# A change to a kernel

A Trainium2 kernel in Tile. Each change is traced through the code before it is run; then its result is given, and at the end why.

## The inputs

From the reference program:

~~~python
D_MODEL = 2048
BATCH = 1
SEQ = 256
DEPTH = 1
DEC_BATCH = 1
DEC_SEQ = 256
PAST_LEN = 128
GRID_W = 64
HEAD_DIM = 128
NA_HEADS = 8
DN_HEADS = 8
NA_WIDTH = NA_HEADS * HEAD_DIM
DN_WIDTH = DN_HEADS * HEAD_DIM
MIX_WIDTH = NA_WIDTH + DN_WIDTH
NA_ROWS_MAX = 8
NA_COLS = 16
CONV_K = 5
CHUNK = 64
D_FF = -(-8 * D_MODEL // (3 * 256)) * 256
RMS_EPS = 1e-6
L2_EPS = 1e-6
OFF_NA = 0
OFF_DN = OFF_NA + 3 * NA_WIDTH
OFF_Z = OFF_DN + 3 * DN_WIDTH
OFF_B = OFF_Z + DN_WIDTH
OFF_A = OFF_B + 2 * DN_HEADS
IN_COLS = OFF_A + 2 * DN_HEADS
kernel_name = "hybrid_na_gdn_encoder"
_drawn_inputs = setup_inputs
def setup_inputs(seed: int = 0) -> dict:
    key = jax.random.key(seed)
    ks = jax.random.split(key, 16)
    f32 = jnp.float32
    nrm = lambda k, shape, fan_in: jax.random.normal(k, shape, f32) * (fan_in ** -0.5)
    gain = lambda k, shape: 1.0 + 0.02 * jax.random.normal(k, shape, f32)
    dt = jnp.exp(jax.random.uniform(ks[7], (DEPTH, 2, DN_HEADS), f32,
                                    math.log(1e-3), math.log(1e-1)))
    return {
        "x_prompt": jax.random.normal(ks[0], (BATCH, SEQ, D_MODEL), f32),
        "x_sample": jax.random.normal(ks[1], (DEC_BATCH, DEC_SEQ, D_MODEL), f32),
        "norm_mix_w": gain(ks[2], (DEPTH, D_MODEL)),
        "w_in": nrm(ks[3], (DEPTH, D_MODEL, IN_COLS), D_MODEL),
        "na_rpb": 0.02 * jax.random.normal(ks[4], (DEPTH, NA_HEADS, 2 * NA_ROWS_MAX - 1, 2 * NA_COLS - 1), f32),
        "dn_conv_w": nrm(ks[5], (DEPTH, CONV_K, 3 * DN_WIDTH), CONV_K),
        "dn_A_log": jnp.log(jax.random.uniform(ks[6], (DEPTH, 2, DN_HEADS), f32, 1.0, 16.0)),
        "dn_dt_bias": dt + jnp.log(-jnp.expm1(-dt)),
        "dn_norm_w": gain(ks[8], (DEPTH, HEAD_DIM)),
        "w_out": nrm(ks[9], (DEPTH, MIX_WIDTH, D_MODEL), MIX_WIDTH),
        "norm_ffn_w": gain(ks[10], (DEPTH, D_MODEL)),
        "w_gate": nrm(ks[11], (DEPTH, D_MODEL, D_FF), D_MODEL),
        "w_up": nrm(ks[12], (DEPTH, D_MODEL, D_FF), D_MODEL),
        "w_down": nrm(ks[13], (DEPTH, D_FF, D_MODEL), D_FF),
        "final_norm_w": gain(ks[14], (D_MODEL,)),
    }
def setup_inputs(seed=0):
    import zlib
    import numpy as np
    out = dict(_drawn_inputs(seed))
    spreads = {}
    factors = {'norm_mix_w': 3.866,
     'na_rpb': 45.881,
     'dn_norm_w': 6.195,
     'norm_ffn_w': 11.796,
     'final_norm_w': 7.759}
    for name, (base, spread) in spreads.items():
        noise = np.random.default_rng([zlib.crc32(name.encode()), seed]).standard_normal(out[name].shape)
        drawn = base * np.exp(spread * noise) if base else spread * noise
        out[name] = __import__('jax').numpy.asarray(drawn.astype(out[name].dtype))
    for name, factor in factors.items():
        out[name] = (out[name] * factor).astype(out[name].dtype)
    return out
~~~

## The kernel

This version passes the check below. Parts that the changes do not touch are left out, as marked.

~~~python
from contextlib import ExitStack
import concourse.bass as bass
import concourse.tile as tile
from concourse import mybir
from concourse.masks import make_identity
from concourse._compat import with_exitstack
F32 = mybir.dt.float32
F32R = mybir.dt.float32r
BF16 = mybir.dt.bfloat16
I32 = mybir.dt.int32
AF = mybir.ActivationFunctionType
ALU = mybir.AluOpType
AX = mybir.AxisListType
PSUM = bass.MemoryType.PSUM
DRAM = bass.MemoryType.DRAM
P = 128
T = 512
D = 2048
KT = D // P
H = 8
NB = 2
L = 256
C = 64
FF = 5632
NFF = FF // P
SEG = 4
NSEG = NFF // SEG
NPAIR = NFF // 2
GROUP = 8
NGROUP = 2
SEG0 = NGROUP * GROUP // 2
FIRST_SEG, MID_SEG, LAST_SEG = 9, 8, 10
EPS = 1e-6
QSCALE = 128 ** -0.5
BLK = 16
AHEAD = 120
NA_START = 5
NA_GAP = 13
PV_GAP = 5
KQ_START = 20
KQ_GAP = 8
CORE_START = 2
S_GAP = 3
R_GAP = 3
LANE_START = 4
N_GAP = 2
FIN_GAPS = (2, 5, 5, 7)
LANE_WORK = 1800
RSTD_AT = 2
GATE_START = 8
OPEN_AT = 0
HALF, BAND = 32, 40
WARM = 26
ROW_FACTORS = 24
DECAY_HEAD = 3
Q = 16
def r32(ap):
    return ap.bitcast(F32)
@with_exitstack
def hybrid_encoder(ctx: ExitStack, tc: tile.TileContext, xT, w_in, w_ba, w_out, w_gate,
# ... lines 61 to 64 left out
    tt = nc.vector.tensor_tensor
    ts = nc.vector.tensor_scalar
    stt = nc.vector.scalar_tensor_tensor
    pin = tc.keep_in_program_order
    def mm(*a, **k):
        pin(nc.tensor.matmul(*a, **k))
    def transpose(*a):
        pin(nc.tensor.transpose(*a))
    cons = ctx.enter_context(tc.tile_pool(name="cons", bufs=1, side="left"))
    wp = ctx.enter_context(tc.tile_pool(name="wp", bufs=2, side="left"))
    cp_cm = tc.tile_pool(name="cp", bufs=1, side="right")
    cp = cp_cm.__enter__()
    xp_cm = tc.tile_pool(name="xp", bufs=1, side="left")
    xp = xp_cm.__enter__()
    dp = ctx.enter_context(tc.tile_pool(name="dp", bufs=1, space=DRAM))
    pg = ctx.enter_context(tc.tile_pool(name="pg", bufs=3, space=PSUM))
    nwm = cons.tile([P, KT], F32, name="nwm")
    nc.scalar.dma_start(nwm, nw_mix)
    ones_r = cons.tile([P, P], F32R, name="ones")
    ones = r32(ones_r)
    nc.vector.memset(ones, 1.0)
    ident = cons.tile([P, P], F32, name="ident")
    make_identity(nc, ident)
    epsc = cons.tile([P, 1], F32, name="epsc")
    nc.vector.memset(epsc, EPS)
    nwf = cons.tile([P, KT], F32, name="nwf")
    nc.gpsimd.dma_start(nwf, nw_ffn)
    nwl = cons.tile([P, KT], F32, name="nwl")
    nc.gpsimd.dma_start(nwl, nw_fin)
    cw = cons.tile([P, 24, 5], F32, name="cw")
    nc.gpsimd.dma_start(cw, conv_w)
    lpar = cons.tile([P, 2], F32, name="lpar")
    nc.gpsimd.dma_start(lpar, lane_par)
    rcol = cons.tile([P, 4], F32, name="rcol")
    dnw = cons.tile([P, 1], F32, name="dnw")
    nc.gpsimd.dma_start(dnw, dn_nw)
    s_ba = dp.tile([4, 32, T], F32, name="s_ba")
    s_rstd = dp.tile([1, T], F32, name="s_rstd")
    s_qq = dp.tile([4, H, NB, C], F32, name="s_qq")
    s_kq = dp.tile([H, P, 4, 4, C], F32, name="s_kq")
    s_gram = dp.tile([4, H * NB, C, 2, C], F32, name="s_gram")
    s_uq = dp.tile([8, H * NB, C, 2, C], F32, name="s_uq")
    s_na = dp.tile([H, P, T], F32, name="s_na")
    s_h1 = dp.tile([KT, P, T], F32, name="s_h1")
    s_h2 = dp.tile([KT, P, T], F32, name="s_h2")
    s_act = [dp.tile([GROUP, P, 5 * L], F32, name=f"s_act{i}") for i in range(NGROUP)]
    s_act += [dp.tile([2, P, 4 * L], F32, name=f"s_act{i}") for i in (MID_SEG, FIRST_SEG, LAST_SEG)]
    def act_rows(p):
        if p < NGROUP * GROUP:
            return s_act[p // GROUP], p % GROUP
        return s_act[NGROUP + p // 2 - MID_SEG], p % 2
    def split(hi, lo, src, scale=None):
        if scale is None:
            act(out=hi, in_=src, func=AF.Copy)
            tt(lo, src, r32(hi), ALU.subtract)
        else:
            act(out=hi, in_=src, func=AF.Copy, scale=scale)
            stt(lo, src, scale, r32(hi), ALU.mult, ALU.subtract)
    def load_w(src, shape):
        raw = wp.tile([P] + shape, F32, tag="raw", bufs=3, name="w_raw")
        nc.sync.dma_start(raw, src)
        hi = wp.tile([P] + shape, F32R, tag="hi", bufs=3, name="w_hi")
        lo = wp.tile([P] + shape, F32R, tag="lo", bufs=3, name="w_lo")
        with tc.high_priority(offset=AHEAD):
            split(hi, lo, raw)
        return hi, lo
    def mm3(ps, wh, wl, xh, xl, start, stop):
        mm(ps, wh, xh, start=start, stop=False)
        mm(ps, wh, xl, start=False, stop=False)
        mm(ps, wl, xh, start=False, stop=stop)
    def newton_rsqrt(out, x, pool):
        a = pool.tile(list(x.shape), F32, tag="nw", bufs=2, name="nw")
        ai, oi = a.bitcast(I32), out.bitcast(I32)
        ts(ai, x.bitcast(I32), 1, None, ALU.logical_shift_right)
        ts(oi, ai, -1, 0x5f3759df, ALU.mult, ALU.add)
        for _ in range(3):
            stt(a, out, -0.5, x, ALU.mult, ALU.mult)
            tt(a, a, out, ALU.mult)
            stt(out, a, 1.5, out, ALU.add, ALU.mult)
# ... lines 144 to 146 left out
    def advance(queue):
        while queue:
            try:
                next(queue[0])
                return
            except StopIteration:
                queue.pop(0)
    def pump():
        advance(chains)
        advance(side)
    LEVEL, DONE = "level", "done"
    def together(*gens):
        gens = list(gens)
        while gens:
            turn = gens[:]
            while turn:
                said = [(g, next(g, DONE)) for g in turn]
                gens = [g for g in gens if (g, DONE) not in said]
                turn = [g for g, v in said if v == LEVEL]
            if gens:
                yield
    def pause(n):
        for _ in range(n):
            yield
    def half_gemm(ps, src, xs, start, stop, every=2):
        advance(vector_work)
        wh, wl = load_w(src, [8, P])
        for k in range(8):
            mm3(ps, wh[:, k], wl[:, k], xs[k][0], xs[k][1],
                start and k == 0, stop and k == 7)
            if k % every == every - 1:
                pump()
    def col_tile(src, xs):
        ps = pg.tile([P, T], F32, tag="g", name="ps_g")
        half_gemm(ps, src[0], xs[:8], True, False)
        half_gemm(ps, src[1], xs[8:], False, True)
        return ps
    def rstd_bcast(ssq_ps, out, pool, bufs=2, tag="sq"):
        sd = pool.tile([P, T], F32, tag=tag, bufs=bufs, name="sd")
        act(out=sd, in_=ssq_ps, func=AF.Sqrt, scale=1.0 / D, bias=epsc)
        for i in range(0, T, P):
            nc.vector.reciprocal(out[:, i:i + P], sd[:, i:i + P])
    xhi = [xp.tile([P, 8, T], F32R, tag=f"x{i}", name=f"xhi{i}") for i in range(2)]
    xlo = [xp.tile([P, 8, T], F32R, tag=f"x{i + 2}", name=f"xlo{i}") for i in range(2)]
    xs = [(xhi[k // 8][:, k % 8], xlo[k // 8][:, k % 8]) for k in range(KT)]
    wk_cm = tc.tile_pool(name="wk", bufs=1, side="left", reuse_waits="tile")
    wk = wk_cm.__enter__()
    psm = ctx.enter_context(tc.tile_pool(name="psm", bufs=3, space=PSUM))
    pso = ctx.enter_context(tc.tile_pool(name="pso", bufs=1, space=PSUM))
    def sm_tile():
        return psm.tile([P, T], F32, tag="s", name="ps_s")
    kkq = cp.tile([P, C, 2, C], F32, tag="c", name="kkq")
    rstd = wk.tile([P, T], F32, tag="rstd", name="rstd")
    ini_cm = tc.tile_pool(name="ini", bufs=1, side="right", reuse_waits="tile")
    ini = ini_cm.__enter__()
    xr = [ini.tile([P, 2, T], F32, tag=f"xr{j}", name="x_raw") for j in range(8)]
    ba_raw = ini.tile([P, KT, 32], F32, tag="bar", name="ba_raw")
    baw = ini.tile([P, KT, 32], F32, tag="baw", name="ba_w")
    k0w = {}
    def split_x(k):
        x, w = xr[k // 2][:, k % 2], nwm[:, k:k + 1]
        pin(act(out=xs[k][0], in_=x, func=AF.Copy, scale=w))
        stt(xs[k][1], x, w, r32(xs[k][0]), ALU.mult, ALU.subtract)
# ... lines 210 to 213 left out
    def load_first(c, k):
        if k % 8 == 0:
            pool, bufs = (ini, 1) if (c, k) == (1, 8) else (wp, 3)
            k0w[c, k // 8] = [pool.tile([P, 8, P], dt, tag=tag, bufs=bufs, name="w_" + tag)
                              for tag, dt in (("hi", F32R), ("lo", F32R), ("raw", F32))]
        hi, lo, raw = [t[:, k % 8:k % 8 + 4] for t in k0w[c, k // 8]]
        nc.sync.dma_start(raw, w_in[c, k // 8][:, k % 8:k % 8 + 4])
        pin(act(out=hi, in_=raw, func=AF.Copy))
        tt(lo, raw, r32(hi), ALU.subtract)
# ... lines 223 to 237 left out
    def square_sum():
        acc = ini.tile([P, T], F32, tag="acc", name="ssq_acc")
        for k in range(KT):
            sq = acc if k == 0 else ini.tile([P, T], F32, tag="sq", bufs=2, name="x_sq")
            pin(act(out=sq, in_=xr[k // 2][:, k % 2], func=AF.Square))
            if k:
                tt(acc, acc, sq, ALU.add)
        parts = [ini.tile([P, T], F32R, tag="sq", bufs=2, name="ssq_" + nm) for nm in ("hi", "lo")]
        split(*parts, acc)
        return parts
    def column_sums(ps, parts):
        for i, part in enumerate(parts):
            mm(ps, ones_r, part, start=(i == 0), stop=(i == 1))
    def token_rstd(parts):
        ps = sm_tile()
        column_sums(ps, parts)
        rstd_bcast(ps, rstd, ini)
        ini_cm.__exit__(None, None, None)
    def evac(ps, tag, bufs=1, pool=None):
        t = (pool or wk).tile([P, T], F32, tag=tag, bufs=bufs, name="ev_" + tag)
        pin(tt(t, ps, rstd, ALU.mult))
        return t
    ps_ba = pso.tile([P, T], F32, tag="o0", name="ps_ba")
    def ba_gemm(ks):
        for k in ks:
            g = k % 4 * 32
            mm(ps_ba[g:g + 32], baw[:, k], xr[k // 2][:, k % 2], start=(k < 4), stop=(k >= KT - 4),
               skip_group_check=True)
    ps_k0, ps_q0 = [pg.tile([P, T], F32, tag="g", name="ps_g") for _ in range(2)]
# ... lines 267 to 272 left out
    ps_k1 = pg.tile([P, T], F32, tag="g", name="ps_g")
# ... lines 274 to 284 left out
    ba = wk.tile([P, T], F32, tag="xi", bufs=2, name="ba")
# ... lines 286 to 289 left out
    POS = ((0, 3), (1, 2))
    half = (slice(0, 64), slice(64, 128))
    def ranged(ap, pp):
        a = ap.rearrange("p (b c t) -> p b c t", b=NB, c=4)
        return a[:, :, 0:4:3] if pp == 0 else a[:, :, 1:3]
    def conv_silu(ps, ct, out):
        xi = evac(ps, "xi", 2)
        ac = wk.tile([P, T], F32, tag="cacc", bufs=1, name="cacc")
# ... lines 298 to 306 left out
        for pp in range(2):
            pin(act(out=o5[:, :, pp], in_=ranged(ac, pp), func=AF.Silu))
    na_cm = tc.tile_pool(name="na", bufs=1, side="right", reuse_waits="tile")
    na = na_cm.__enter__()
    squares = []
    def kq_post(h, kq):
# ... lines 313 to 328 left out
        for b, gv in enumerate(grams):
            gs = na.tile([P, 2, 2, C], F32, tag=("kT", "vT")[b], name="gs")
# ... lines 331 to 335 left out
        if four:
            qrow = na.tile([P, T], F32, tag="vn", name="qrow")
# ... lines 338 to 346 left out
    ln_cm = tc.tile_pool(name="ln", bufs=1, side="right", reuse_waits="tile")
    ln = ln_cm.__enter__()
    tab = wk.tile([P, 2, 4, 16], F32, tag="scs", name="tab")
    scs, egk = tab[:, 0], tab[:, 1]
    egq = wk.tile([P, 8, H], F32, tag="egq", name="egq")
    rqs = wk.tile([P, 2, 2, H], F32, tag="rqs", name="rqs")
    LN = {(0, 0): 0, (0, 1): 16, (0, 2): 64 + 16, (0, 3): 64,
          (1, 0): 64 + 48, (1, 1): 64 + 32, (1, 2): 32, (1, 3): 48}
    egl = wk.tile([P, P], F32, tag="egl", name="egl")
    def vec(nm, w=C):
        return ln.tile([P, w], F32, tag=nm, name=nm)
    gt = {}
    def gates():
# ... lines 360 to 394 left out
        on = vec("on")
        nc.vector.memset(on, 1.0)
        G = vec("G")
# ... lines 398 to 408 left out
        kd, eg, el = vec("kd", 2 * C), vec("eg"), vec("el", 1)
# ... lines 410 to 415 left out
        E = ln.tile([P, C, C], F32, tag="E", name="E")
        nc.gpsimd.memset(E, 0.0)
        far = ln.tile([P, Q, Q], F32, tag="far", name="far")
# ... lines 419 to 425 left out
    def decays(q):
        G, E, far = gt["G"], gt["E"], gt["far"]
        sl = slice(q * Q, q * Q + Q)
        blocks = [E[half[0], sl, q * Q:], E[half[1], sl, :q * Q + Q]]
        for hf, to in enumerate((G[half[0], q * Q:], G[half[1], :q * Q + Q])):
            shape = [C, Q, to.shape[1]]
            tt(blocks[hf], to[:, None].broadcast_to(shape),
               G[half[hf], sl, None].broadcast_to(shape), ALU.subtract)
        tt(E[:, sl, sl], E[:, sl, sl], far, ALU.add)
        for b in blocks:
            pin(act(out=b, in_=b, func=AF.Exp))
    def lanes():
        beta, kd, eg, dg, E = (gt[n] for n in ("beta", "kd", "eg", "dg", "E"))
# ... lines 439 to 446 left out
        for q, sl in enumerate(quarters):
            pin(nc.scalar.copy(kkq[half[1], sl], kkq[half[0], sl]))
            if q % 2:
                yield
        def norms(src, nm):
            x, s, r = vec(nm + "x"), vec(nm + "s"), vec(nm + "r")
            pin(ts(x, src, EPS, None, ALU.add))
            newton_rsqrt(r, x, ln)
            tt(s, x, r, ALU.mult)
            return s, r
# ... lines 457 to 500 left out
        W = ln.tile([P, C, C], F32, tag="E", name="W")
# ... lines 502 to 512 left out
        for c in range(1, C):
            for s0 in range(0, c, BLK):
                s1 = min(s0 + BLK, c)
                n, j = s1 - s0, c - s0
                pr = ln.tile([P, BLK * C], F32, tag="prod", bufs=2, name="prod")
# ... lines 518 to 541 left out
    SLOTS = ((1, 1), (1, 0), (0, 0), (0, 1))
    for h in range(H):
        kq = wk.tile([P, 2, T], F32, tag="kq", bufs=2, name="kq")
# ... lines 545 to 548 left out
        squares.append(na.tile([P, T], F32, tag=("s0", "s1", "pT", "pU")[h % 4], name="q_sq"))
        pin(act(out=squares[h], in_=kq[:, 1], func=AF.Square))
# ... lines 551 to 558 left out
        for slot, (hf, w) in enumerate(SLOTS):
            nc.gpsimd.dma_start(s_kq[h, :, :, slot], chunks[:, hf, w])
        chains.append(kq_post(h, kq))
    def by_rows(ap, b):
        return ap[:, b * L:b * L + L].rearrange("p (r c) -> p r c", r=4)
    def part(s, c0, shift, n):
        a = s.rearrange("p q k -> p (q k)")[:, c0:]
        return bass.AP(a.tensor, a.offset,
                       [a.ap[0], (L + shift * (C - BAND if shift > 0 else BAND), 2), (C, 4), (1, n)])
    probs = {}
    def attend(h, qT, kT, v):
        bias = na.tile([P, 2, 4 * BAND], F32, tag="bias", bufs=2, name="bias")
# ... lines 571 to 573 left out
        for b in range(NB):
            ps = sm_tile()
            pq.append(ps)
            for qi in range(2):
                k0 = qi * (C - BAND)
                mm(ps[:, qi * 4 * BAND:(qi + 1) * 4 * BAND], qT[:, (2 * qi + b) * P:(2 * qi + b + 1) * P],
                   by_rows(kT, b)[:, :, k0:k0 + BAND], start=True, stop=True)
        sc = []
        for b in range(NB):
            if b not in probs:
                probs[b] = na.tile([P, 2, L], F32, tag=f"s{b}", name="na_s")
                nc.gpsimd.memset(part(probs[b], BAND, -1, C - BAND), 0.0)
            sc.append(probs[b])
            s = part(probs[b], 0, 1, BAND)
            mx = na.tile([P, 2], F32, tag="mx", bufs=2, name="mx")
            sm = na.tile([P, 2], F32, tag="sm", bufs=2, name="sm")
# ... lines 590 to 600 left out
        while not v:
            yield
        pv = sm_tile()
        for i in range(4):
            transpose(pv[:, i * P:i * P + P], v[0][:, i * P:i * P + P], ident)
        vn = na.tile([P, 4, P], F32, tag="vn", name="vn")
# ... lines 607 to 609 left out
        for b in range(NB):
            pt = sm_tile()
            for kt in range(2):
                for qi in range(2):
                    transpose(by_rows(pt, kt)[:, :, qi * HALF:qi * HALF + HALF],
                              sc[b][:, qi, kt * P:kt * P + P], ident)
            t = na.tile([P, 2, L], F32, tag=("pT", "pU")[b], name="pT")
            nc.scalar.copy(t, pt.rearrange("p (q k) -> p q k", q=2))
            pT.append(t)
        yield from pause(PV_GAP)
        no = wk.tile([P, T], F32, tag="xi", bufs=2, name="na_o")
        po = sm_tile()
        for b in range(NB):
            for kt in range(2):
                mm(po[:, b * L:b * L + L], vn[:, b * 2 + kt], pT[b][:, kt],
                   start=(kt == 0), stop=(kt == 1))
        nc.scalar.copy(no, po)
        nc.scalar.dma_start(s_na[h], no)
    for h in range(H):
        ps = col_tile(w_in[16 + 3 * h], xs)
        qT = na.tile([P, T], F32, tag="qT", name="qT")
# ... lines 631 to 634 left out
        kT = na.tile([P, T], F32, tag="kT", name="kT")
        pin(stt(kT, ps, QSCALE, rstd, ALU.mult, ALU.mult))
        v = []
        chains.append(attend(h, qT, kT, v))
        ps = col_tile(w_in[16 + 3 * h + 2], xs)
        vT = na.tile([P, T], F32, tag="vT", name="vT")
        pin(nc.scalar.copy(vT, ps))
        v.append(vT)
    dr_cm = tc.tile_pool(name="dr", bufs=1, side="right", reuse_waits="tile")
    state = {}
    waiting = []
    def open_recurrence():
        if state or vector_work:
            return
        ln_cm.__exit__(None, None, None)
        dr = dr_cm.__enter__()
        UQ = []
        for i in range(2):
            UQ.append([dr.tile([P, NB, 2, P], F32, tag=f"uq{i}{t}", name=f"uq{i}") for t in range(4)])
            for u in UQ[i]:
                nc.gpsimd.memset(u, 0.0)
        state.update(dr=dr, UQ=UQ,
                     dmix=cp.tile([P, 2, H, T], F32R, tag="c", name="dmix"))
    prepared, outputs, gate, traced, finished = {}, {}, {}, set(), set()
    fetched = {}
    def fetch(h):
        kq = wk.tile([P, 4, 4, C], F32, tag="kq", bufs=2, name="kq2")
        nc.sync.dma_start(kq, s_kq[h])
        fetched[h] = state["UQ"][h % 2], kq
    def fetch_step(h, t):
        u = state["UQ"][h % 2][t]
        for w in range(2):
            for hf in range(2):
                at = (1 - hf, hf)[w]
                pin(nc.gpsimd.dma_start(
                    u[half[(hf, 1 - hf)[w]], :, w, at * C:at * C + C],
                    s_uq[LN[hf, t] // 16, h * NB:h * NB + NB, :, w].rearrange("b s c -> s b c")))
    def prepare(h, vT):
        dr = state["dr"]
        while h > 1 and not {h - 2, h - 2 ^ 1} <= traced:
            yield
        if h not in fetched:
            fetch(h)
        uq, kq = fetched[h]
        yield from pause(3 + h % 2)
        pv, pk = sm_tile(), sm_tile()
        for i in range(4):
            transpose(pv[:, i * P:i * P + P], vT[:, i * P:i * P + P], ident)
        for i in range(4):
            transpose(pk[:, i * P:i * P + P], kq[:, i, 1:3].rearrange("p w c -> p (w c)"), ident)
        vn = na.tile([P, NB, 2, P], F32, tag=("vT", "s1")[h % 2], name="dvn")
        nc.scalar.copy(vn, pv.rearrange("p (b q d) -> p b q d", b=NB, q=2))
        kd = dr.tile([P, 3, NB, P], F32, tag="kd", bufs=2, name="kd")
        pk4 = pk.rearrange("p (b q d) -> p b q d", b=NB, q=2)
        for st in range(3):
            pp = 0 if st in (0, 3) else 1
            tt(kd[:, st], pk4[:, :, pp],
               scs[:, st, h * NB:h * NB + NB, None].broadcast_to([P, NB, P]), ALU.mult)
        prepared[h] = (uq, kq, vn, kd)
        yield
    def recur(h, O):
        dr = state["dr"]
        uq, kq, vn, kd = prepared[h]
        os_ = na.tile([P, 2, NB, P], F32, tag="bias", bufs=2, name="os")
        S = None
        for st in range(4):
            pp = 0 if st in (0, 3) else 1
            dirs = (0, 1) if st < 2 else (1, 0)
            later = []
            if S is None:
                rv = vn[:, :, pp]
            else:
                yield from pause(S_GAP)
                pks = sm_tile().rearrange("p (f b e) -> p f b e", f=2, b=NB)
                for hf in range(2):
                    for b in range(NB):
                        two = kq[:, 2 * b + pp, 2 - 2 * hf:4 - 2 * hf]
                        mm(pks[:, hf, b], two.rearrange("p w c -> p (w c)"), S[:, dirs[hf], b],
                           start=True, stop=True)
                l0 = h * NB
                rv = dr.tile([P, NB, P], F32, tag=f"r{h % 2}", name="r")
                for b in range(NB):
                    for hf in range(2):
                        a = half[hf]
                        stt(rv[a, b], pks[a, hf, b], egk[a, st, l0 + b:l0 + b + 1], vn[a, b, pp],
                            ALU.mult, ALU.add)
                for hf in range(2):
                    for b in range(NB):
                        eq = egq[half[b], LN[hf, st] // 16, h:h + 1]
                        o, q = os_[half[b], pp, hf], pks[half[1 - hf], hf, b]
                        if st == 2:
                            later.append((o, q, eq, o, ALU.mult, ALU.add))
                        else:
                            act(out=o, in_=q, func=AF.Copy, scale=eq)
                yield from pause(R_GAP)
            pn = sm_tile()
            pn3 = pn.rearrange("p (w b e) -> p w b e", w=2, b=NB)[:, 0]
            for b in range(NB):
                mm(pn3[:, b], uq[st][:, b, 0], rv[:, b], start=True, stop=True)
            n = dr.tile([P, NB, P], F32, tag=f"n{h % 2}", name="n")
            nc.scalar.copy(n, pn3)
            for a in later:
                stt(*a)
            yield from pause(N_GAP)
            if st < 3:
                pS = [None, None]
                for hf in range(2):
                    t = sm_tile() if hf else pg.tile([P, T], F32, tag="g", name="ps_s")
                    pS[dirs[hf]] = t[:, :2 * P].rearrange("p (b e) -> p b e", b=NB)
                for b in range(NB):
                    for hf in range(2):
                        a = half[1 - hf]
                        mm(pS[dirs[hf]][:, b], kd[a, st, b], n[a, b], start=True, stop=True)
                Sn = dr.tile([P, 2, NB, P], F32, tag=f"S{h % 2}", bufs=2, name="S")
                if S is None:
                    for d in range(2):
                        nc.scalar.copy(Sn[:, d], pS[d])
                else:
                    for d in range(2):
                        ch = st if d == 0 else 3 - st
                        for b in range(NB):
                            lane = d * 64 + ch * 16 + h * NB + b
                            stt(Sn[:, d, b], S[:, d, b], egl[:, lane:lane + 1], pS[d][:, b],
                                ALU.mult, ALU.add)
                S = Sn
                yield LEVEL
            for b in range(NB):
                for hf in range(2):
                    a = half[1 - hf]
                    mm(O[hf][half[b], h % 2, pp], uq[st][a, b, 1, hf * C:hf * C + C],
                       n[a, b], start=(st == 0 and h % 2 == 0), stop=(st > 1),
                       skip_group_check=True)
            if h + 2 < H:
                fetch_step(h + 2, st)
        traced.add(h)
        outputs[h] = os_
    def recur_pair(h):
        while not {h, h + 1} <= set(prepared):
            yield
        yield from pause(CORE_START)
        O = [pso.tile([P, T], F32, tag=f"o{hf}", name="ps_o")
             .rearrange("p (i q e) -> p i q e", i=2, q=2) for hf in range(2)]
        yield from together(recur(h, O), recur(h + 1, O))
        for i in range(2):
            for hf in range(2):
                os_ = outputs[h + i][:, :, hf]
                tt(os_, os_, O[hf][:, i], ALU.add)
        side.append(finish_pair(h))
    def finish_pair(h):
        dr, dmix = state["dr"], state["dmix"]
        ssq = dr.tile([P, 2, 2, NB], F32, tag="ssq", bufs=2, name="ssq")
        yo = na.tile([P, T], F32, tag="pT", name="yo")
        for i in range(2):
            for pp in (1, 0):
                for hf in range(2):
                    act(out=yo[:, :P], in_=outputs[h + i][:, pp, hf], func=AF.Square,
                        scale=rqs[:, pp, hf, h + i:h + i + 1], accum_out=ssq[:, i, pp, hf:hf + 1])
        yield
        rs = dr.tile([P, 2, 2, NB], F32, tag="rs", bufs=2, name="rs_o")
        ts(ssq, ssq, 1.0 / P, EPS, ALU.mult, ALU.add)
        newton_rsqrt(rs, ssq, dr)
        tt(ssq, rs, rqs[:, :, :, h:h + 2].rearrange("p q f i -> p i q f"), ALU.mult)
        for i in range(2):
            for pp in (1, 0):
                os_ = outputs[h + i]
                tt(os_[:, pp], os_[:, pp], ssq[:, i, pp, :, None].broadcast_to([P, NB, P]),
                   ALU.mult)
        yield from pause(FIN_GAPS[h // 2])
# ... lines 803 to 805 left out
        for i in range(2):
            po = sm_tile()
            to = po.rearrange("p (b q f c) -> p q f b c", b=NB, q=2, f=2)
            for pp in range(2):
                for hf in range(2):
                    transpose(to[:, pp, hf], outputs[h + i][:, pp, hf], ident)
            pos.append(po.rearrange("p (b q t) -> p b q t", b=NB, q=2))
        for i in range(2):
            if i:
                yo = na.tile([P, T], F32, tag="pT", name="yo")
            for pp in range(2):
                tt(ranged(yo, pp), pos[i][:, :, pp].rearrange("p b (c t) -> p b c t", c=2),
                   ranged(gate[h + i], pp), ALU.mult)
            split(dmix[:, 0, h + i], dmix[:, 1, h + i], yo, dnw)
            finished.add(h + i)
    def start_waiting():
        open_recurrence()
        while state and waiting:
            h, vT = waiting.pop(0)
            side.append(together(prepare(h, vT[0]), prepare(h + 1, vT[1])))
            chains.append(recur_pair(h))
    late = []
    for h in range(0, H, 2):
        vT = []
        for i in range(2):
            if h + i == OPEN_AT:
# ... lines 832 to 834 left out
                for t in range(4):
                    for k in range(2):
                        fetch_step(k, t)
                        if t == 0:
                            fetch(k)
            while h and h + i - 2 not in prepared:
                pump()
            vT.append(na.tile([P, T], F32, tag=("qT", "kT")[i], name="dvT"))
            ps = pg.tile([P, T], F32, tag="g", name="ps_g")
# ... lines 844 to 849 left out
            else:
                conv_silu(ps, 16 + h + i, vT[i])
        waiting.append((h, vT))
        start_waiting()
        for i in range(h, h + 2):
# ... lines 855 to 860 left out
    nmh = xp.tile([P, 8, T], F32R, tag="x0", name="nmh")
    nml = xp.tile([P, 8, T], F32R, tag="x2", name="nml")
    h1 = [xp.tile([P, 8, T], F32, tag=f"x{2 * i + 1}", name=f"h1_{i}") for i in range(2)]
# ... lines 864 to 873 left out
    for i in pairs:
        ps = pg.tile([P, T], F32, tag="g", name="ps_g")
# ... lines 876 to 883 left out
    for i in pairs[:2]:
        ps = pg.tile([P, T], F32, tag="g", name="ps_g")
# ... lines 886 to 889 left out
    st_cm = tc.tile_pool(name="st", bufs=1, side="right", reuse_waits="tile")
    st = st_cm.__enter__()
    hks = []
    for i, ps in zip(pairs[:2], early):
        hk = st.tile([P, T], F32, tag="hk", bufs=2, name="hk")
# ... lines 895 to 898 left out
    hp_cm = tc.tile_pool(name="hp", bufs=1, side="left", reuse_waits="tile")
    hp = hp_cm.__enter__()
    XC = [hp.tile([P, 7, 2, L], F32R, tag=f"xc{k}", name="xc") for k in range(8)]
    ga_cm = tc.tile_pool(name="gA", bufs=1, side="left", reuse_waits="tile")
    gA = ga_cm.__enter__()
    acc = gA.tile([P, T], F32, tag="acc", name="ssq_acc2")
    A11, S3, S1, A12, S2, S4, A22 = range(7)
    for n, i in enumerate(pairs):
# ... lines 907 to 909 left out
        else:
            hk = st.tile([P, T], F32, tag="hk", bufs=2, name="hk")
            nc.sync.dma_start(hk, s_h1[i])
            ps = pg.tile([P, T], F32, tag="g", name="ps_g")
# ... lines 914 to 917 left out
        if i < 8:
            cmb = st.tile([P, 7, L], F32, tag="cmb", name="cmb")
            a21 = st.tile([P, L], F32, tag="a21", name="a21")
# ... lines 921 to 932 left out
        sq = acc if n == 0 else st.tile([P, T], F32, tag="sq", name="h_sq")
# ... lines 934 to 937 left out
    def product(ps, w, xs, first, done=False, plain=False):
        wh, wl = w
        n = len(xs)
        wide = [(ps, wh[:, k], x) for k, x in enumerate(xs)]
        narrow = [(ps[:, 0], wl[:, k], x[:, 0]) for k, x in enumerate(xs)]
        if plain:
            order[0] = 0
        work = narrow + wide if order[0] % 2 else wide + narrow
        order[0] += 1
        for m, (out, w, x) in enumerate(work):
            mm(out, w, x, start=(first and m == 0), stop=(done and m == 2 * n - 1),
               skip_group_check=True)
    def plus_both(out, a, ps, op=ALU.add):
        if a is None:
            nc.scalar.copy(out, ps[:, 1])
            tt(out, out, ps[:, 0], ALU.add)
        else:
            tt(out, ps[:, 0], a, op)
            tt(out, out, ps[:, 1], ALU.add)
    def w_split(src):
        n = src.shape[1]
        hi = wp.tile([P, 8, P], F32R, tag="hi", bufs=3, name="w_hi")[:, :n]
        lo = wp.tile([P, 8, P], F32R, tag="lo", bufs=3, name="w_lo")[:, :n]
        split(hi, lo, src)
        return hi, lo
    def ahead():
        return tc.high_priority(offset=AHEAD)
    def plus(dst, src):
        nc.gpsimd.dma_start(dst, src, accum_op=ALU.add)
    def weight_sums(w4, new_w):
        w11, w21, w12, w22 = w4
        with tc.high_priority(offset=3 * AHEAD):
            first, second = new_w("first"), new_w("second")
            nc.sync.dma_start(second, w12)
            nc.sync.dma_start(first, w11)
            plus(second, w22)
            plus(first, w12)
        return first, second
    def block(w4, sums, xof, p1_pool, new_out, opened=None, lead=False, late=None, beside=None,
# ... lines 977 to 979 left out
        with tc.high_priority(offset=3 * AHEAD):
            b11, b21, b22 = [wp.tile([P, 8, P], F32, tag="raw", bufs=3, name=nm)
# ... lines 982 to 988 left out
        def bank(pool_, tag, nm):
            return pool_.tile([P, T], F32, tag=tag, name=nm).rearrange("p (a t) -> p a t", a=2)
        def step(ps, src, c, first_, done=False, plain=False):
            with ahead():
                w = w_split(src)
            product(ps, w, xof(c), first_, done, plain)
# ... lines 995 to 1006 left out
        p1 = p1_pool.tile([P, L], F32, tag="p1", name="p1")
# ... lines 1008 to 1014 left out
        p7 = fp.tile([P, 2, L], F32, tag="p7", name="p7")
# ... lines 1016 to 1032 left out
        u2 = fp.tile([P, L], F32, tag="u2", name="u2")
# ... lines 1034 to 1050 left out
    def token_rstd2():
        ps = sm_tile()
        column_sums(ps, state["ssq"])
        state["rstd2"] = gA.tile([P, T], F32, tag="acc", name="rstd2")
        rstd_bcast(ps, state["rstd2"], state["fp"], 1, "p7")
    def open_gate():
        st_cm.__exit__(None, None, None)
        cp_cm.__exit__(None, None, None)
        sA_pool = ctx.enter_context(tc.tile_pool(name="sA", bufs=1, side="right",
                                                 reuse_waits="tile"))
        state["new_sA"] = lambda: sA_pool.tile([P, 2, SEG, T], F32R, tag="sA", name="aA")
        state["gb_cm"] = tc.tile_pool(name="gB", bufs=1, side="right", reuse_waits="tile")
        state["gB"] = state["gb_cm"].__enter__()
        state["fp_cm"] = tc.tile_pool(name="fp", bufs=1, side="right", reuse_waits="tile")
        state["fp"] = state["fp_cm"].__enter__()
        state["sA"] = state["new_sA"]()
        state["ssq"] = [state["fp"].tile([P, 5, L], F32R, tag="u4", bufs=2, name="ssq2")[:, :2]
# ... lines 1068 to 1070 left out
    def scaled(src, f, pool, new_out, opened=None):
        w4 = (src[f, 0], src[f, 1], src[f + 1, 0], src[f + 1, 1])
        sums = weight_sums(w4, lambda nm: pool.tile([P, 8, P], F32, tag=nm, name="w_" + nm))
        out = block(w4, sums, lambda c: [x[:, c] for x in XC], gA, new_out, opened,
                    opened is not None)
        a = out.rearrange("p (f b) t -> p f (b t)", f=2)
        tt(a, a, state["rstd2"][:, None, :].broadcast_to([P, 2, T]), ALU.mult)
        return out
    for p in range(NPAIR):
        g4 = scaled(w_gate, 2 * p, gA,
                    lambda: state["fp"].tile([P, 4, L], F32, tag="g4", name="ga"),
# ... lines 1082 to 1084 left out
        def new_up():
            u5.append(state["fp"].tile([P, 5, L], F32, tag="u4", bufs=2, name="up"))
            return u5[0][:, :4]
# ... lines 1088 to 1106 left out
    ht = ctx.enter_context(tc.tile_pool(name="ht", bufs=1, side="left", reuse_waits="tile"))
    hT = [ht.tile([P, 8, T], F32, tag=f"h{i}", name=f"hT{i}") for i in range(2)]
    def hrow(i):
        return hT[i // 8][:, i % 8]
    def hcol(j):
        return hT[j // 4][:, 2 * j % 8:2 * j % 8 + 2]
    hq_cm = tc.tile_pool(name="hq", bufs=1, side="left", reuse_waits="tile")
    hq = hq_cm.__enter__()
    fq = ctx.enter_context(tc.tile_pool(name="fq", bufs=1, side="right", reuse_waits="tile"))
    state["fp"] = fq
    XD = {c: hq.tile([P, GROUP, 2, L], F32R, tag=f"xd{c}", name="xd")
          for c in (A11, S3, S1, S2, S4, A22)}
    def ring(shape, nm):
        return fq.tile([P] + shape, F32, tag="ra", bufs=5, name=nm)
    def quarter(g, k0, q):
        raw = ring([4, L], "raw_q")
        nc.gpsimd.dma_start(raw, s_act[g][k0:k0 + 4, :, q * L:q * L + L].rearrange("k p t -> p k t"))
        return raw
    def spread(c, k0, src):
        x = XD[c][:, k0:k0 + 4]
        split(x[:, :, 0], x[:, :, 1], src)
# ... lines 1128 to 1144 left out
    def load_act(s):
        a = state["new_sA"]()
        for i in range(2):
            raw = ring([2 * T], "raw_a")
            rows, row = act_rows(2 * s + i)
            nc.gpsimd.dma_start(raw, rows[row])
            split(a[:, 0, 2 * i:2 * i + 2].rearrange("p k t -> p (k t)"),
                  a[:, 1, 2 * i:2 * i + 2].rearrange("p k t -> p (k t)"), raw)
        return a
    def down(s, a, g, first=False):
        work = combine(g)
        for j in range(8):
            for _ in range(2 if j < 4 else 1):
                next(work, None)
            ps = [pg.tile([P, T], F32, tag="g", name="ps_g"), sm_tile()]
# ... lines 1160 to 1172 left out
    def group_sums(g, j):
        return weight_sums([w_group[g, j, i] for i in range(4)],
                           lambda nm: ring([GROUP, P], "w_" + nm))
# ... lines 1176 to 1179 left out
        def spread_last(i):
            x = XD[A12][:, 4 * i:4 * i + 4]
            pin(act(out=x[:, :, 0], in_=raws[i], func=AF.Copy))
            pin(tt(x[:, :, 1], raws[i], r32(x[:, :, 0]), ALU.subtract))
        sums = [[ring([GROUP, P], nm) for nm in ("w_second", "w_first")][::-1]]
        act_next = []
        def new_out():
            out = ring([4, L], "out")
            if j < 7:
                sums.append(group_sums(g, j + 1))
            return out
# ... lines 1191 to 1200 left out
    def down_half(aseg, b):
        cols = slice(b * L, b * L + L)
        def ready(j):
            if j < 2:
                keep.append(load_w(w_down[LAST_SEG - SEG0, j], [2, SEG, P]))
                return
            keep.append([qp.tile([P, 2, SEG, P], F32R, tag=f"{nm}{j}", name=nm)
                         for nm in ("wd_hi", "wd_lo")])
            split(*keep[j], raws[j])
        def column(ps, j, i):
            wh, wl = keep[j]
            for k in range(SEG):
                mm3(ps, wh[:, i, k], wl[:, i, k], aseg[:, 0, k, cols], aseg[:, 1, k, cols],
                    k == 0, k == SEG - 1)
        for j in range(8):
            while b == 0 and len(keep) < min(8, j + 3):
                ready(len(keep))
            one = pg.tile([P, T], F32, tag="g", name="ps_g")
# ... lines 1219 to 1225 left out
            for i in range(2):
                if i:
                    one = pg.tile([P, T], F32, tag="g", name="ps_g")
# ... lines 1229 to 1232 left out
    def scale_rows(b, rs, out, pieces):
        for k, n in pieces:
            yo = out[:, k:k + n] if b else ring([n, L], "yo")
            tt(yo, hT[k // 8][:, k % 8:k % 8 + n, b * L:b * L + L],
               rs[:, None, :].broadcast_to([P, n, L]), ALU.mult)
            nc.sync.dma_start(y[b, k // 4, :, k % 4:k % 4 + n], yo)
            yield
    def first_norm(acc, sq):
        for part in (acc[:, 1], sq):
            tt(acc[:, 0], acc[:, 0], part, ALU.add)
        yield from pause(3)
        ps = sm_tile()[:, :L]
        mm(ps, ones, acc[:, 0], start=True, stop=True)
        rs = qp.tile([P, L], F32, tag="rs", name="rs")
        act(out=rs, in_=ps, func=AF.Sqrt, scale=1.0 / D, bias=epsc)
        for i in range(0, L, C):
            nc.vector.reciprocal(rs[:, i:i + C], rs[:, i:i + C])
        yield from pause(3)
        yield from scale_rows(0, rs, None, ((0, 1), (1, 3), (4, 4), (8, 4), (12, 2), (14, 2)))
    TURNED = 6
    def last_norm(acc, sq):
        sums, rs = sm_tile(), sm_tile()[:, :L]
        tok = [pso.tile([P, T], F32, tag=f"o{i}", name="ps_o") for i in range(2)] + [sm_tile()]
        turned = [qp.tile([P, T], F32, tag=f"tk{i}", name="tok") for i in range(3)]
        scaled_ = [pg.tile([P, T], F32, tag="g", name="ps_g") for _ in range(3)]
        def place(k, i):
            bank, at = (i, k) if k < 4 else (2, 2 * (k - 4) + i)
            return bank, slice(at * P, at * P + P)
        def turn(bank):
            for k in range(TURNED):
                for i in range(2):
                    if place(k, i)[0] == bank:
                        transpose(tok[bank][:, place(k, i)[1]],
                                  hT[0][:, k, L + i * P:L + i * P + P], ident)
        def add(part, first, last):
            for i in range(2):
                mm(sums[:, i:i + 1], part[:, i * P:i * P + P], ones[:, :1],
                   start=(first and i == 0), stop=last, skip_group_check=True)
# ... lines 1271 to 1276 left out
        sd = cons.tile([P, 2], F32, tag="sd", bufs=2, name="sd3")
        act(out=sd, in_=sums[:, :2], func=AF.Sqrt, scale=1.0 / D, bias=epsc)
        nc.vector.reciprocal(sd, sd)
        dgs = qp.tile([P, 2, P], F32, tag="dgs", name="dgs")
        pin(act(out=dgs[:, 1], in_=ident, func=AF.Copy, scale=sd[:, 1:2]))
        ts(dgs[:, 0], ident, sd[:, 0:1], None, ALU.mult)
        for bank in (1, 2):
# ... lines 1284 to 1302 left out
    def finish(aseg, b):
        t0, t1 = b * L, b * L + L
        acc = qp.tile([P, 2, L], F32, tag="acc", bufs=2, name="ssq_acc3")
        for n, m in down_half(aseg, b):
            hk = hT[n // 8][:, n % 8:n % 8 + m, t0:t1]
            sq = acc[:, :m] if n == 0 else qp.tile([P, 2, L], F32, tag="fsq", bufs=2, name="f_sq")[:, :m]
# ... lines 1309 to 1321 left out
    qp = ctx.enter_context(tc.tile_pool(name="qp", bufs=1, side="left", reuse_waits="tile"))
    keep, raws = [], {}
    for j in range(2, 8):
        raws[j] = qp.tile([P, 2, SEG, P], F32, tag=f"raw{j}", name="wd_raw")
# ... lines 1326 to 1336 left out
    def tiles(w):
        k, n = w.shape
        return w.reshape(2, 8, P, n // P, P).transpose(3, 0, 2, 1, 4)
# ... lines 1340 to 1358 left out
    for nm, src in (("nw_mix", f["norm_mix_w"][0]), ("nw_ffn", f["norm_ffn_w"][0]),
                    ("nw_fin", f["final_norm_w"])):
# ... lines 1361 to 1364 left out
    dr = r[None, :] - r[:, None] + 7
# ... lines 1366 to 1377 left out
_NAMES = ["xT", "w_in", "w_ba", "w_out", "w_gate", "w_up", "w_down", "w_group", "nw_mix", "nw_ffn", "nw_fin",
          "na_bias", "conv_w", "lane_par", "dn_nw"]
def kernel(**inputs):
# ... lines 1381 to 1388 left out
    for name in _NAMES:
        a = lay[name]
        arrays[f"in_{name}_dram"] = a
        args.append(nc.dram_tensor(f"in_{name}_dram", a.shape, _mybir.dt.from_np(a.dtype), kind="ExternalInput").ap())
    out = nc.dram_tensor("out_0_dram", (NB, 4, P, 4, L), _mybir.dt.float32, kind="ExternalOutput").ap()
# ... lines 1394 to 1400 left out
~~~

## The check

Each version is built for the chip and then run in the instruction-level simulator with its race detector on. The run must end, and the outputs must be finite and agree with the reference within bounds. A version can fail by a data race, a semaphore race, a deadlock, NaN or inf, wrong values, a read of memory that it has not written, or a refusal by the build. The simulator fills memory that was never written with NaN and refuses most reads of bytes that still belong to an earlier tile. Tile gives a tile its slot at its first write; tiles of one tag take their slots in the order in which the code first writes them, while other ready work may be reordered; a deadlock over slots is found when the kernel is built.

## Change 1, to the kernel above

~~~diff
--- before.py
+++ after.py
@@ -650,12 +650,13 @@
         dr = dr_cm.__enter__()
         UQ = []
         for i in range(2):
-            UQ.append([dr.tile([P, NB, 2, P], F32, tag=f"uq{i}{t}", name=f"uq{i}") for t in range(4)])
-            for u in UQ[i]:
-                nc.gpsimd.memset(u, 0.0)
+            UQ.append([dr.tile([P, NB, 2, C], F32, tag=f"uq{i}{t}", name=f"uq{i}") for t in range(4)])
         state.update(dr=dr, UQ=UQ,
                      dmix=cp.tile([P, 2, H, T], F32R, tag="c", name="dmix"))
     prepared, outputs, gate, traced, finished = {}, {}, {}, set(), set()
+    def place(hf, b):
+        return half[hf if b else 1 - hf]
+    QUADS = ((0, 0), (0, 1), (1, 1), (1, 0))
     fetched = {}
     def fetch(h):
         kq = wk.tile([P, 4, 4, C], F32, tag="kq", bufs=2, name="kq2")
@@ -663,12 +664,14 @@
         fetched[h] = state["UQ"][h % 2], kq
     def fetch_step(h, t):
         u = state["UQ"][h % 2][t]
-        for w in range(2):
-            for hf in range(2):
-                at = (1 - hf, hf)[w]
-                pin(nc.gpsimd.dma_start(
-                    u[half[(hf, 1 - hf)[w]], :, w, at * C:at * C + C],
-                    s_uq[LN[hf, t] // 16, h * NB:h * NB + NB, :, w].rearrange("b s c -> s b c")))
+        n = h * NB
+        for hf in range(2):
+            src = s_uq[LN[hf, t] // 16, n:n + NB].rearrange("b s w c -> w s b c")
+            pin(nc.gpsimd.dma_start(u[half[hf], :, 0], src[0]))
+        for hf in range(2):
+            src = s_uq[LN[hf, t] // 16, n:n + NB].rearrange("b s w c -> w s b c")
+            for b in range(NB):
+                pin(nc.gpsimd.dma_start(u[place(hf, b), b, 1], src[1, :, b]))
     def prepare(h, vT):
         dr = state["dr"]
         while h > 1 and not {h - 2, h - 2 ^ 1} <= traced:
@@ -688,8 +691,10 @@
         pk4 = pk.rearrange("p (b q d) -> p b q d", b=NB, q=2)
         for st in range(3):
             pp = 0 if st in (0, 3) else 1
-            tt(kd[:, st], pk4[:, :, pp],
-               scs[:, st, h * NB:h * NB + NB, None].broadcast_to([P, NB, P]), ALU.mult)
+            for b, to, a in ((0, slice(0, P), slice(0, P)), (1, *half), (1, *half[::-1])):
+                n = h * NB + b
+                f = scs[a, st, n:n + 1]
+                tt(kd[to, st, b], pk4[a, b, pp], f.broadcast_to(list(kd[to, st, b].shape)), ALU.mult)
         prepared[h] = (uq, kq, vn, kd)
         yield
     def recur(h, O):
@@ -729,8 +734,9 @@
                 yield from pause(R_GAP)
             pn = sm_tile()
             pn3 = pn.rearrange("p (w b e) -> p w b e", w=2, b=NB)[:, 0]
-            for b in range(NB):
-                mm(pn3[:, b], uq[st][:, b, 0], rv[:, b], start=True, stop=True)
+            for b, hf in QUADS:
+                mm(pn3[place(hf, b), b], uq[st][half[hf], b, 0], rv[half[hf], b],
+                   start=True, stop=True)
             n = dr.tile([P, NB, P], F32, tag=f"n{h % 2}", name="n")
             nc.scalar.copy(n, pn3)
             for a in later:
@@ -741,10 +747,9 @@
                 for hf in range(2):
                     t = sm_tile() if hf else pg.tile([P, T], F32, tag="g", name="ps_s")
                     pS[dirs[hf]] = t[:, :2 * P].rearrange("p (b e) -> p b e", b=NB)
-                for b in range(NB):
-                    for hf in range(2):
-                        a = half[1 - hf]
-                        mm(pS[dirs[hf]][:, b], kd[a, st, b], n[a, b], start=True, stop=True)
+                for b, hf in QUADS:
+                    a = place(hf, b)
+                    mm(pS[dirs[hf]][:, b], kd[a, st, b], n[a, b], start=True, stop=True)
                 Sn = dr.tile([P, 2, NB, P], F32, tag=f"S{h % 2}", bufs=2, name="S")
                 if S is None:
                     for d in range(2):
@@ -758,12 +763,10 @@
                                 ALU.mult, ALU.add)
                 S = Sn
                 yield LEVEL
-            for b in range(NB):
-                for hf in range(2):
-                    a = half[1 - hf]
-                    mm(O[hf][half[b], h % 2, pp], uq[st][a, b, 1, hf * C:hf * C + C],
-                       n[a, b], start=(st == 0 and h % 2 == 0), stop=(st > 1),
-                       skip_group_check=True)
+            for b, hf in QUADS:
+                a = place(hf, b)
+                mm(O[hf][half[b], h % 2, pp], uq[st][a, b, 1], n[a, b],
+                   start=(st == 0 and h % 2 == 0), stop=(st > 1), skip_group_check=True)
             if h + 2 < H:
                 fetch_step(h + 2, st)
         traced.add(h)
~~~

### Trace

1. The hunks, in order.
- Hunk 1: the `uq{i}{t}` tiles shrink from `[P, NB, 2, P]` to `[P, NB, 2, C]`, and the GpSimd memsets go. New names are `place` and `QUADS`.
- Hunk 2: `fetch_step` issues 2 + 4 DMAs in place of 4, from `s_uq` into `u`.
- Hunk 3: the `kd` multiply becomes three `tt` per step. They read PSUM `pk4` and SBUF `scs`, and the halves are swapped for b=1.
- Hunk 4: `pn3` (tag `s`, one bank) gets four 64×64-tile matmuls in place of two full ones.
- Hunk 5: the `pS` matmuls use `place` and the `QUADS` order.
- Hunk 6: the `O[hf]` matmuls (tags `o0`, `o1`) do the same.
The writers of `s_uq` and `scs` (in lanes) are partly left out and are not guessed at.

2. `place` evaluates to: place(0,0)=half[1], place(1,0)=half[0], place(0,1)=half[0], place(1,1)=half[1]. So b=0 keeps the old `half[1-hf]` and b=1 is flipped. The later name `place` in `last_norm` is local to that function and does not disturb this one.

3. Does the removed memset leave unwritten bytes? For w=0, `u[half[hf], :, 0]` over hf=0,1 covers 128 partitions and both b. For w=1, b=0 writes half[1] then half[0], and b=1 writes half[0] then half[1]. All of `[128, 2, 2, 64]` is written. `src` after "w s b c" gives `src[0]` as [64, 2, 64] and `src[1, :, b]` as [64, 64], both matching their destinations. The first writer of each `u` is now the DMA in `fetch_step`. With the memset go its write-after-write edge and the old full matmuls' wait for its zeros, which the new code does not read, so this place is closed.

4. Values of `n`. In the old code, w=0 placed the block of hf at rows half[hf] and columns (1-hf)·64, with zeros elsewhere. The output partitions half[1-hf] therefore held U_hf^T · rv[half[hf]]. The new code computes the same 64-deep product into `pn3[place(hf, b), b]`. For b=0 this is the old place, and for b=1 the halves are swapped. The four writes cover all partitions of columns 0:128 (b=0) and 128:256 (b=1), so `nc.scalar.copy(n, pn3)` reads written bytes only.

5. Values of `kd`. The old `kd[half[1-hf], st, b]` belongs to direction `dirs[hf]`. For b=1 the new reader takes `kd[half[hf], st, 1]`, which must hold the source partitions half[1-hf]. The tuple `(1, *half)` gives to=half[0], a=half[1], and the reversed tuple gives to=half[1], a=half[0]. Both `pk4[a, ...]` and `scs[a, ...]` are taken at a, so the scale follows the data. The index `n = h*NB + b` runs 0, 1 at h=0 and 14, 15 at h=7, inside 16. The values agree.

6. Legality of that `tt`. It has one PSUM input and one SBUF input, both starting at partition 64, and an output starting at partition 0. The Trainium skill, "VectorE: DVE Perf Modes", states that the compiler compares the start partitions of SBUF inputs, and that the hang needs two SBUF tensor inputs in different quadrants. Only one input is in SBUF here, so neither condition arises. The shift is 64 partitions wide, between aligned halves. The neighbouring `tt` calls write disjoint parts of `kd` and read the same `pk` bank from the same engine.

7. The `pS` matmuls have these row tiles (operand start partitions) and banks, in order:
- (0,0): rows 64, bank pS[dirs[0]], columns 0:128.
- (0,1): rows 0, bank pS[dirs[1]].
- (1,1): rows 64, bank pS[dirs[1]], columns 128:256.
- (1,0): rows 0, bank pS[dirs[0]].
In the old code each bank saw a single row tile, `a = half[1 - hf]`, for both b. Now each bank gets both row tiles. The outputs are `[:, b]`, all 128 partitions, so all four quadrants are shared.

8. Can the second and third matmuls be in flight together? They are adjacent in the pinned TensorE order, use rows 0-63 and rows 64-127, and write one PSUM tile at disjoint columns. The Trainium skill, "TensorE: Matmul & The Clock Gate", states that matmuls in distinct row groups run concurrently, starting a few ns apart. Program order of start and end therefore does not separate them. The Trainium skill, "PSUM — Partial Sum Buffer", states that two TensorE writes from different row tiles of one tiling mode into one bank and quadrant raise the collision error, and that software must synchronise them. Here the writes are 128 fp32 columns wide, and both have K=64 and M=128, so the tiling mode is the same. Tile gives two TensorE instructions queue order only. No printed line puts a wait between the two: `pin` only orders issue, and the third matmul's inputs `kd` and `n` are already complete when the second one starts. This happens at h=0, st=0 and at every st<3 of every head. It is a bank conflict.

9. Does `pn3` meet the same fault earlier? All four matmuls write one bank:
- (0,0): rows 0, output partitions 64-127.
- (0,1): rows 64, output partitions 0-63.
- (1,1): rows 64, output partitions 64-127.
- (1,0): rows 0, output partitions 0-63.
Adjacent pairs either share a row tile or write different quadrants. The first and third do differ in row tile and share quadrants 2-3, as do the second and fourth on quadrants 0-1. The four use four distinct array tiles, so all can overlap, and no wait lies between them. The old code used one full-array tile for this bank. The conflict therefore appears here too, and at st=0 it comes before `pS`.

10. Written-bits in `pn` and `pS`: every matmul has `start=True, stop=True` and nothing accumulates. A later start clears bits but leaves data, so the values stand.

11. The `O[hf]` matmuls. `O[0]` gets (0,0) with rows 64 into half[0], and (1,0) with rows 0 into half[1]. `O[1]` gets rows 0 into half[0] and rows 64 into half[1]. Each bank and quadrant keeps one row tile for both heads, so by quadrant there is no collision. The start flag at st=0 of the even head still occurs once per bank and half, and the order between heads under `together` is unchanged. The odd head's first write finds clear bits and overwrites. The operand `uq[st][a, b, 1]` sits at place(hf, b), where step 3 put it.

12. Space shrinks by 1 KiB per tile over 8 tiles. The refill `fetch_step(h + 2, st)` still follows the last read of `uq[st]` in program order, and Tile tracks that dependency.

13. Weighing: coverage, values and slots all close. What remains is TensorE writes from different row tiles into one bank and quadrant with no wait between them. It is met first in `pn3` at h=0, st=0, then back to back in `pS[dirs[1]]`, and the pinned order makes it arise on every schedule. The Trainium skill does not say whether the build refuses this pattern or the race detector reports it. The forecast is a PSUM bank conflict reported as a data race, with a build refusal as the second candidate.

Verdict before the run: it fails with a data race (chance of passing: 30 in 100).

### Result

The version failed with a data race.

~~~text
PsumBankConflict: PSUM bank conflict (core 0): PE WRITE(ps_s_4693) and the earlier PE WRITE(ps_s_4693) both use PSUM bank 4, partitions 64-95, and nothing orders them: the earlier instruction is PE instruction #2388 and engine PE is only synchronized with PE instructions through #2365. PSUM collision: two Tensor Engine matmuls from different row tiles (stationary operands at SBUF partitions 0 and 64, tiling mode 64x64) write the same PSUM bank quadrant (partitions 64-127 and 64-127) without ordering. The PE array runs different row tiles of one tiling mode concurrently; on trn2 this is NRT error 1004 (PSUM_COLLISION) at 4 or more fp32 columns per matmul and silently wrong sums at 1-2 columns.
Prior Instruction I-4694 :  PE Matmult wait:S[Activation_49]>=380 out=[dt.float32@ps_s_4693_set+32768:[[512, 64], [1, 128]]] in=[dt.float32@dvn_4626_set:[[512, 64], [1, 128]], dt.float32@uq0_4348_set:[[256, 64], [1, 64]]] start_tensor_calc=True stop_tensor_calc=True tile_size=(64, 64) tile_position=(0, 64) 
Current Instruction I-4696 :  PE Matmult out=[dt.float32@ps_s_4693_set+32896:[[512, 64], [1, 128]]] in=[dt.float32@dvn_4626_set+33024:[[512, 64], [1, 128]], dt.float32@uq0_4348_set+16512:[[256, 64], [1, 64]]] start_tensor_calc=True stop_tensor_calc=True tile_size=(64, 64) tile_position=(64, 64) 
~~~

## Trying a fix

Step 9 found it: I-4694 is pair (0,0), row tile 0, and I-4696 is (1,1), row tile 64, both into partitions 64-127 of `pn`. The b=1 flip in `place` sets it off, in `pS` too (step 8). Dropping it, with `kd` matched, separates both.

~~~diff
--- before.py
+++ after.py
@@ -656,5 +656,5 @@
     prepared, outputs, gate, traced, finished = {}, {}, {}, set(), set()
     def place(hf, b):
-        return half[hf if b else 1 - hf]
+        return half[1 - hf]
     QUADS = ((0, 0), (0, 1), (1, 1), (1, 0))
     fetched = {}
@@ -692,8 +692,6 @@
         for st in range(3):
             pp = 0 if st in (0, 3) else 1
-            for b, to, a in ((0, slice(0, P), slice(0, P)), (1, *half), (1, *half[::-1])):
-                n = h * NB + b
-                f = scs[a, st, n:n + 1]
-                tt(kd[to, st, b], pk4[a, b, pp], f.broadcast_to(list(kd[to, st, b].shape)), ALU.mult)
+            tt(kd[:, st], pk4[:, :, pp],
+               scs[:, st, h * NB:h * NB + NB, None].broadcast_to([P, NB, P]), ALU.mult)
         prepared[h] = (uq, kq, vn, kd)
         yield
~~~

Row tile 0 now writes only partitions 64-127 of `pn`, and row tile 64 only 0-63. Each `pS` bank and each `O[hf]` bank has one row tile. `kd`, `n` and the second block of `uq` agree on `half[1 - hf]`. The narrow tiles and 64x64 products stay, and no PSUM tile is added. The remaining risk is a fault in the new DMAs or later products that the first error hid; it looks small. Chance of passing: 90 in 100.

The patched version passed the check.

The patched version passed, though it was not run on a chip. The patch cures the fault: within `pn` each row tile keeps its own partition half, and each `pS` bank takes one row tile. It gives up the b=1 swap, the split `kd` multiply, and two of the four array positions in `pn`. The compact `uq` tiles and their DMAs stay. The two edits were run together only.

## Why change 1 failed

The rule is the one that the message and the Trainium skill, "PSUM — Partial Sum Buffer", share: different row tiles of one tiling mode must not write one bank and quadrant unordered. The kernel before the change was safe because `pn3` was written by full-array matmuls and each `pS` bank saw one row tile.

That page also quotes the vendor's wider wording, by whole bank, where the message goes by quadrant. `pn` still takes two row tiles in one bank, on different quadrants, which is not run on a chip.

The trace in hindsight. The forecast was right. Step 9 decided it: its "first and third" matmuls are the pair in the message. Step 8 supplied the rule. The result settles step 13's doubt: the build accepts the pattern and the simulator reports it. The build also accepted step 6's partition-shifted `tt`, which the patched version no longer has. The patched version keeps the DMA cover of step 3, with w=1 now placed alike for both b, and its pass supports that for the simulator alone. Step 8's `pS` conflict was not reached in the failing run. Steps 4 and 5 compared new layouts with old ones and did not need the left-out writers of `s_uq` and `scs`.

To carry over. When a full-array matmul is split into row tiles, or operands move to other row tiles, list the row tile, bank and output quadrants of every matmul in the group, non-adjacent pairs included. Two row tiles of one tiling mode writing one bank and quadrant need separate quadrants, separate banks, or a wait or an explicit drain between them, even at disjoint columns.
